# Expert loop of the MoE layer: initial credits for the output-buffer semaphores `y_a`, `y_d` and `y_st`, with the wait thresholds re-based on all engines

A Trainium2 kernel in raw Bass, reviewed for correctness before it was run.

## The reference

~~~python
import math
import jax, jax.numpy as jnp
from jax import lax
import numpy as np
D_MODEL = 1024
BATCH = 1
SEQ = 128
DEPTH = 2
DEC_BATCH = 1
DEC_SEQ = 256
PAST_LEN = 128
GRID_W = 64
N_EVEN = (DEPTH + 1) // 2
N_ODD = DEPTH // 2
LRU_WIDTH = D_MODEL // 2
LRU_HEADS = 8
LRU_BLOCK = LRU_WIDTH // LRU_HEADS
LRU_C = 8.0
LRU_CONV = 4
SC_WIDTH = D_MODEL // 2
SC_CONV = 3
IN_WIDTH = 2 * LRU_WIDTH + 3 * SC_WIDTH
N_HEADS = 16
HEAD_DIM = D_MODEL // N_HEADS
WIN_R = 8
WIN_C = 16
Q_BLOCK = 128
D_FF = 2816
N_EXPERTS = 8
TOP_K = 2
EPS = 1e-6
NEG_INF = -1e30
kernel_name = "hybrid_diffusion_rglru_shortconv_natten_moe_step"
def rmsnorm(x, g):
    xf = x.astype(jnp.float32)
    y = xf * lax.rsqrt(jnp.mean(xf * xf, axis=-1, keepdims=True) + EPS)
    return (y * g.astype(jnp.float32)).astype(x.dtype)
def adaln(cond, w_mod_l, b_mod_l):
    mod = jax.nn.silu(cond) @ w_mod_l + b_mod_l
    return jnp.split(mod[:, None, :], 6, axis=-1)
def modulate(x, shift, scale):
    return x * (1 + scale) + shift
def depthwise_conv(x, w, b, pad_left):
    k_w = w.shape[0]
    seq = x.shape[1]
    xp = jnp.pad(x, ((0, 0), (pad_left, k_w - 1 - pad_left), (0, 0)))
    y = b + xp[:, 0:seq] * w[0]
    for k in range(1, k_w):
        y = y + xp[:, k:k + seq] * w[k]
    return y
def block_diag(x, w, b):
    bsz, seq = x.shape[0], x.shape[1]
    xh = x.reshape(bsz, seq, LRU_HEADS, LRU_BLOCK)
    return jnp.einsum('blhi,hij->blhj', xh, w).reshape(bsz, seq, LRU_WIDTH) + b
def linear_scan(a, b, h0, reverse):
    edge = -1 if reverse else 0
    b = b.at[:, edge].add(a[:, edge] * h0)
    def combine(left, right):
        a_l, b_l = left
        a_r, b_r = right
        return a_l * a_r, a_r * b_l + b_r
    _, h = lax.associative_scan(combine, (a, b), axis=1, reverse=reverse)
    return h
def rg_lru(xc, wa, ba, wx, bx, lam, h0, reverse):
    xf = xc.astype(jnp.float32)
    r = jax.nn.sigmoid(block_diag(xc, wa, ba)).astype(jnp.float32)
    i = jax.nn.sigmoid(block_diag(xc, wx, bx)).astype(jnp.float32)
    log_a = -LRU_C * r * jax.nn.softplus(-lam.astype(jnp.float32))
    a = jnp.exp(log_a)
    b = jnp.sqrt(-jnp.expm1(2.0 * log_a)) * (i * xf)
    return linear_scan(a, b, h0.astype(jnp.float32), reverse)
def recurrent_conv_mixer(hn, p, i, h0):
    r_w, s_w = LRU_WIDTH, SC_WIDTH
    proj = hn @ p['w_in'][i]
    x_lru, g_lru, b_sc, c_sc, v_sc = jnp.split(proj, [r_w, 2 * r_w, 2 * r_w + s_w, 2 * r_w + 2 * s_w], axis=-1)
    xc = depthwise_conv(x_lru, p['lru_conv_w'][i], p['lru_conv_b'][i], LRU_CONV // 2)
    h_f = rg_lru(xc, p['lru_wa'][i, 0], p['lru_ba'][i, 0], p['lru_wx'][i, 0], p['lru_bx'][i, 0],
                 p['lru_lam'][i, 0], h0[:, 0], False)
    h_b = rg_lru(xc, p['lru_wa'][i, 1], p['lru_ba'][i, 1], p['lru_wx'][i, 1], p['lru_bx'][i, 1],
                 p['lru_lam'][i, 1], h0[:, 1], True)
    y_lru = (h_f + h_b).astype(hn.dtype) * jax.nn.gelu(g_lru)
    y_sc = b_sc * depthwise_conv(c_sc * v_sc, p['sc_conv_w'][i], p['sc_conv_b'][i], SC_CONV // 2)
    out = jnp.concatenate([y_lru, y_sc], axis=-1) @ p['w_out'][i]
    return out, h_f, h_b
def qkv_heads(hn, w_qkv_l):
    bsz, seq = hn.shape[0], hn.shape[1]
    qkv = (hn @ w_qkv_l).reshape(bsz, seq, 3, N_HEADS, HEAD_DIM).transpose(2, 0, 3, 1, 4)
    return qkv[0], qkv[1], qkv[2]
def merge_heads(o):
    bsz, _, seq, _ = o.shape
    return o.transpose(0, 2, 1, 3).reshape(bsz, seq, D_MODEL)
def context_attention(q, k, v):
    bsz, heads, seq, dh = q.shape
    n_blk = seq // Q_BLOCK
    qb = jnp.moveaxis((q * (dh ** -0.5)).reshape(bsz, heads, n_blk, Q_BLOCK, dh), 2, 0)
    def one_block(q_blk):
        s = jnp.einsum('bhqd,bhkd->bhqk', q_blk, k).astype(jnp.float32)
        pr = jax.nn.softmax(s, axis=-1).astype(v.dtype)
        return jnp.einsum('bhqk,bhkd->bhqd', pr, v)
    o = lax.map(one_block, qb)
    return jnp.moveaxis(o, 0, 2).reshape(bsz, heads, seq, dh)
def neighbourhood_attention(q, k, v, k_ctx, v_ctx, rpb_l):
    bsz, heads, n_tok, dh = q.shape
    rows = n_tok // GRID_W
    kr = min(WIN_R, rows)
    kc = WIN_C
    r_idx = jnp.arange(rows)
    col = jnp.arange(GRID_W)
    row_start = jnp.clip(r_idx - kr // 2, 0, rows - kr)
    key_rows = row_start[:, None] + jnp.arange(kr)
    col_start = jnp.clip(col - kc // 2, 0, GRID_W - kc)
    col_mask = (col[None, :] >= col_start[:, None]) & (col[None, :] < col_start[:, None] + kc)
    dr = key_rows - r_idx[:, None] + (WIN_R - 1)
    dc = jnp.clip(col[None, :] - col[:, None], -(kc - 1), kc - 1) + (WIN_C - 1)
    bias = rpb_l[:, dr[:, None, :, None], dc[None, :, None, :]]
    qg = (q * (dh ** -0.5)).reshape(bsz, heads, rows, GRID_W, dh)
    kg = k.reshape(bsz, heads, rows, GRID_W, dh)[:, :, key_rows]
    vg = v.reshape(bsz, heads, rows, GRID_W, dh)[:, :, key_rows]
    s_win = jnp.einsum('bhrqd,bhrkwd->bhrqkw', qg, kg).astype(jnp.float32) + bias.astype(jnp.float32)
    s_win = jnp.where(col_mask[:, None, :], s_win, NEG_INF).reshape(bsz, heads, rows, GRID_W, kr * GRID_W)
    s_ctx = jnp.einsum('bhrqd,bhld->bhrql', qg, k_ctx).astype(jnp.float32)
    pr = jax.nn.softmax(jnp.concatenate([s_win, s_ctx], axis=-1), axis=-1).astype(v.dtype)
    p_win = pr[..., :kr * GRID_W].reshape(bsz, heads, rows, GRID_W, kr, GRID_W)
    p_ctx = pr[..., kr * GRID_W:]
    o = (jnp.einsum('bhrqkw,bhrkwd->bhrqd', p_win, vg)
         + jnp.einsum('bhrql,bhld->bhrqd', p_ctx, v_ctx))
    return o.reshape(bsz, heads, n_tok, dh)
def swiglu(x, wg, wu, wd):
    return (jax.nn.silu(x @ wg) * (x @ wu)) @ wd
def moe(x, w_router_l, wg, wu, wd):
    logits = (x @ w_router_l).astype(jnp.float32)
    top_v, top_i = lax.top_k(logits, TOP_K)
    gates = jax.nn.softmax(top_v, axis=-1)
    combine = jnp.sum(jax.nn.one_hot(top_i, N_EXPERTS, dtype=jnp.float32) * gates[..., None], axis=-2)
    combine = combine.astype(x.dtype)
    out = jnp.zeros_like(x)
    for e in range(N_EXPERTS):
        out = out + combine[..., e:e + 1] * swiglu(x, wg[e], wu[e], wd[e])
    return out
def channel_mixer(hn, p, l):
    idx = l // 2
    if l % 2 == 0:
        return swiglu(hn, p['ffn_w_gate'][idx], p['ffn_w_up'][idx], p['ffn_w_down'][idx])
    return moe(hn, p['w_router'][idx], p['moe_w_gate'][idx], p['moe_w_up'][idx], p['moe_w_down'][idx])
def context_pass(x, c_ctx, p):
    cond = c_ctx[None, :]
    lru_states, ks, vs = [], [], []
    for l in range(DEPTH):
        idx = l // 2
        sh1, sc1, g1, sh2, sc2, g2 = adaln(cond, p['w_mod'][l], p['b_mod'][l])
        hn = modulate(rmsnorm(x, p['norm1_g'][l]), sh1, sc1)
        if l % 2 == 0:
            h0 = jnp.zeros((x.shape[0], 2, LRU_WIDTH), jnp.float32)
            mix, h_f, h_b = recurrent_conv_mixer(hn, p, idx, h0)
            lru_states.append(jnp.stack([h_f[:, -1], h_b[:, 0]], axis=1).astype(x.dtype))
        else:
            q, k, v = qkv_heads(hn, p['w_qkv'][idx])
            mix = merge_heads(context_attention(q, k, v)) @ p['w_o'][idx]
            ks.append(k)
            vs.append(v)
        x = x + g1 * mix
        hn = modulate(rmsnorm(x, p['norm2_g'][l]), sh2, sc2)
        x = x + g2 * channel_mixer(hn, p, l)
    y = rmsnorm(x, p['final_g'])
    return y, jnp.stack(lru_states, axis=1), jnp.stack(ks, axis=1), jnp.stack(vs, axis=1)
def denoise_pass(x, c, state_lru, cache_k, cache_v, p):
    for l in range(DEPTH):
        idx = l // 2
        sh1, sc1, g1, sh2, sc2, g2 = adaln(c, p['w_mod'][l], p['b_mod'][l])
        hn = modulate(rmsnorm(x, p['norm1_g'][l]), sh1, sc1)
        if l % 2 == 0:
            mix, _, _ = recurrent_conv_mixer(hn, p, idx, state_lru[:, idx])
        else:
            q, k, v = qkv_heads(hn, p['w_qkv'][idx])
            o = neighbourhood_attention(q, k, v, cache_k[:, idx], cache_v[:, idx], p['rpb'][idx])
            mix = merge_heads(o) @ p['w_o'][idx]
        x = x + g1 * mix
        hn = modulate(rmsnorm(x, p['norm2_g'][l]), sh2, sc2)
        x = x + g2 * channel_mixer(hn, p, l)
    return rmsnorm(x, p['final_g'])
def setup_inputs(seed: int = 0) -> dict:
    key = jax.random.key(seed)
    k = jax.random.split(key, 33)
    def nrm(i, shape, scale=1.0):
        return jax.random.normal(k[i], shape, jnp.float32) * scale
    d, f = D_MODEL, D_FF
    a_c = jax.random.uniform(k[21], (N_EVEN, 2, LRU_WIDTH), jnp.float32, 0.9, 0.999)
    sig = a_c ** (1.0 / LRU_C)
    lru_lam = jnp.log(sig) - jnp.log1p(-sig)
    mix_w = LRU_WIDTH + SC_WIDTH
    return {
        'x_prompt': nrm(0, (BATCH, SEQ, d)),
        'x_sample': nrm(1, (DEC_BATCH, DEC_SEQ, d)),
        'state_lru': nrm(2, (DEC_BATCH, N_EVEN, 2, LRU_WIDTH), 0.5),
        'cache_k': nrm(3, (DEC_BATCH, N_ODD, N_HEADS, PAST_LEN, HEAD_DIM)),
        'cache_v': nrm(4, (DEC_BATCH, N_ODD, N_HEADS, PAST_LEN, HEAD_DIM)),
        'c': nrm(5, (DEC_BATCH, d)),
        'c_ctx': nrm(6, (d,)),
        'norm1_g': 1.0 + nrm(7, (DEPTH, d), 0.05),
        'norm2_g': 1.0 + nrm(8, (DEPTH, d), 0.05),
        'w_mod': nrm(9, (DEPTH, d, 6 * d), 0.5 * d ** -0.5),
        'b_mod': nrm(10, (DEPTH, 6 * d), 0.02),
        'w_in': nrm(11, (N_EVEN, d, IN_WIDTH), d ** -0.5),
        'lru_conv_w': nrm(12, (N_EVEN, LRU_CONV, LRU_WIDTH), LRU_CONV ** -0.5),
        'lru_conv_b': nrm(13, (N_EVEN, LRU_WIDTH), 0.02),
        'lru_wa': nrm(14, (N_EVEN, 2, LRU_HEADS, LRU_BLOCK, LRU_BLOCK), LRU_BLOCK ** -0.5),
        'lru_ba': nrm(15, (N_EVEN, 2, LRU_WIDTH), 0.02),
        'lru_wx': nrm(16, (N_EVEN, 2, LRU_HEADS, LRU_BLOCK, LRU_BLOCK), LRU_BLOCK ** -0.5),
        'lru_bx': nrm(17, (N_EVEN, 2, LRU_WIDTH), 0.02),
        'lru_lam': lru_lam,
        'sc_conv_w': nrm(18, (N_EVEN, SC_CONV, SC_WIDTH), SC_CONV ** -0.5),
        'sc_conv_b': nrm(19, (N_EVEN, SC_WIDTH), 0.02),
        'w_out': nrm(20, (N_EVEN, mix_w, d), mix_w ** -0.5),
        'ffn_w_gate': nrm(22, (N_EVEN, d, f), d ** -0.5),
        'ffn_w_up': nrm(23, (N_EVEN, d, f), d ** -0.5),
        'ffn_w_down': nrm(24, (N_EVEN, f, d), f ** -0.5),
        'w_qkv': nrm(25, (N_ODD, d, 3 * d), d ** -0.5),
        'w_o': nrm(26, (N_ODD, d, d), d ** -0.5),
        'rpb': nrm(27, (N_ODD, N_HEADS, 2 * WIN_R - 1, 2 * WIN_C - 1), 0.2),
        'w_router': nrm(28, (N_ODD, d, N_EXPERTS), d ** -0.5),
        'moe_w_gate': nrm(29, (N_ODD, N_EXPERTS, d, f), d ** -0.5),
        'moe_w_up': nrm(30, (N_ODD, N_EXPERTS, d, f), d ** -0.5),
        'moe_w_down': nrm(31, (N_ODD, N_EXPERTS, f, d), f ** -0.5),
        'final_g': 1.0 + nrm(32, (d,), 0.05),
    }
def reference(x_prompt, x_sample, state_lru, cache_k, cache_v, c, c_ctx, norm1_g, norm2_g, w_mod, b_mod,
              w_in, lru_conv_w, lru_conv_b, lru_wa, lru_ba, lru_wx, lru_bx, lru_lam, sc_conv_w, sc_conv_b,
              w_out, ffn_w_gate, ffn_w_up, ffn_w_down, w_qkv, w_o, rpb, w_router, moe_w_gate, moe_w_up,
              moe_w_down, final_g):
    p = {
        'norm1_g': norm1_g, 'norm2_g': norm2_g, 'w_mod': w_mod, 'b_mod': b_mod,
        'w_in': w_in, 'lru_conv_w': lru_conv_w, 'lru_conv_b': lru_conv_b,
        'lru_wa': lru_wa, 'lru_ba': lru_ba, 'lru_wx': lru_wx, 'lru_bx': lru_bx, 'lru_lam': lru_lam,
        'sc_conv_w': sc_conv_w, 'sc_conv_b': sc_conv_b, 'w_out': w_out,
        'ffn_w_gate': ffn_w_gate, 'ffn_w_up': ffn_w_up, 'ffn_w_down': ffn_w_down,
        'w_qkv': w_qkv, 'w_o': w_o, 'rpb': rpb,
        'w_router': w_router, 'moe_w_gate': moe_w_gate, 'moe_w_up': moe_w_up, 'moe_w_down': moe_w_down,
        'final_g': final_g,
    }
    y_prompt, new_state_lru, new_cache_k, new_cache_v = context_pass(x_prompt, c_ctx, p)
    y_sample = denoise_pass(x_sample, c, state_lru, cache_k, cache_v, p)
    return (y_prompt, y_sample, new_state_lru, new_cache_k, new_cache_v)
_drawn_inputs = setup_inputs
def setup_inputs(seed=0):
    import zlib
    import numpy as np
    out = dict(_drawn_inputs(seed))
    spreads = {}
    factors = {'lru_ba': 8.0, 'lru_bx': 7.355, 'sc_conv_b': 7.785, 'rpb': 8.0, 'cache_k': 2.725}
    for name, (base, spread) in spreads.items():
        noise = np.random.default_rng([zlib.crc32(name.encode()), seed]).standard_normal(out[name].shape)
        drawn = base * np.exp(spread * noise) if base else spread * noise
        out[name] = __import__('jax').numpy.asarray(drawn.astype(out[name].dtype))
    for name, factor in factors.items():
        out[name] = (out[name] * factor).astype(out[name].dtype)
    return out
~~~

## The kernel before

This version passed the check below.

Parts that the change does not touch are left out, as marked.

~~~python
from contextlib import ExitStack
import numpy as np
import concourse.bass as bass
from concourse import mybir
F32 = mybir.dt.float32
I32 = mybir.dt.int32
U32 = mybir.dt.uint32
ALU = mybir.AluOpType
ACT = mybir.ActivationFunctionType
AX_X = mybir.AxisListType.X
P = 128
D = 1024
KC = D // P
T_PROMPT, T_SAMPLE = 128, 256
TILES = (T_PROMPT + T_SAMPLE) // P
GRID_W = 64
HEADS, HD = 16, 64
WIN_C, RPB_R, RPB_C = 16, 15, 31
LRU_W = 512
LC = LRU_W // P
LRU_C = 8.0
D_FF = 2816
STEPS = 11
SF = D_FF // STEPS
EXPERTS = 8
EPS = 1e-6
NEG = -1e30
GAP = 2
W = T_PROMPT + GAP + T_SAMPLE
S0 = T_PROMPT + GAP
TOK = [0, S0, S0 + P]
SLOT = 6144
SLOTS = 3
UNIT = 2048
COL = {}
# ... lines 36 to 43 left out
N_COLS = columns()
ROWS_B = N_COLS - P
C_ID, C_BEFORE, C_ONES, C_MASK, C_NEG, C_IOTA = 0, 128, 256, 384, 448, 512
C_TOKEN, C_EXP, C_ROW = C_IOTA + 384, C_IOTA + 387, C_IOTA + 395
N_CONST = C_ROW + 8
WORK = 18560
# ... lines 50 to 66 left out
def hybrid_step(nc, consts, x_prompt, x_sample, state_lru, cache_k, cache_v, c, c_ctx, norm1_g, norm2_g,
# ... lines 68 to 72 left out
    with ctx:
        def sb(name, shape, dt=F32):
            return ctx.enter_context(nc.sbuf_tensor(name, shape, dt))
        def sem(name):
            return ctx.enter_context(nc.semaphore(name))
        hn_rows = nc.dram_tensor("hn_rows", (P * TILES, D), F32, kind="Internal").ap()
        y_rows = nc.dram_tensor("y_rows", (EXPERTS * P * TILES + P, D), F32, kind="Internal").ap()
# ... lines 80 to 109 left out
        PW = W + 3
# ... lines 111 to 172 left out
        ps = ctx.enter_context(nc.psum_tensor("ps", [P, 8, 512], F32))
# ... lines 174 to 212 left out
        idx_ok, gathered, xg_turned, xgt_d, xgt_a = (
            [sem(n + k) for k in "ab"] for n in ("idx_ok", "gathered", "xg_turned", "xg_t_dve_", "xg_t_act_"))
        done, y_d, y_a, y_st = ([sem(n + k) for k in "ab"] for n in ("expert_done_", "y_dve_", "y_act_", "y_stored_"))
        collected = sem("collected")
        rounds_over = sem("stores_over")
# ... lines 218 to 223 left out
        F_IN, F_OUT, F_FFN, F_QKV, F_O, F_MOE = 0, 5, 7, 18, 24, 26
# ... lines 225 to 243 left out
        PER = [sum(1 for j in range(STEPS) if moe_slot(j) == s) for s in range(SLOTS)]
        BASE_FULL = [16 * sum(n_dma[m] for m in range(F_MOE) if m % SLOTS == s) for s in range(SLOTS)]
        PER_FREE = [sum(1 for j in range(STEPS - 1) if moe_slot(j) == s) for s in range(SLOTS)]
        BASE_FREE = [sum(frees(m) for m in range(F_MOE) if m % SLOTS == s) for s in range(SLOTS)]
# ... lines 248 to 261 left out
        IN_ORDER = [0, 3, 4, 2, 1]
        QKV_ORDER = [2, 3, 0, 1, 4, 5]
        MOD_SPLIT = [(0, 2), (2, 4), (4, 6), (6, 8), (8, 10), (10, 12)]
# ... lines 265 to 276 left out
        PB = 6
# ... lines 278 to 284 left out
        def _(sp):
# ... lines 286 to 341 left out
            sp.wait_ge(route_ok, 1)
            rounds = sp.value_load(over[0:1, 20:21], min_val=EXPERTS, max_val=2 * EXPERTS)
            with sp.Fori(1, rounds) as i:
                e = sp.snap(i % EXPERTS, min_val=0, max_val=EXPERTS - 1)
                for j in range(STEPS):
# ... lines 347 to 354 left out
        def _(pool):
# ... lines 356 to 371 left out
            pool.wait_ge(hk_st, 16 * TILES)
            rounds = pool.value_load(over[0:1, 20:21], min_val=EXPERTS, max_val=2 * EXPERTS)
            def gather(k, col):
                table = (idx_a, idx_b)[k]
# ... lines 376 to 381 left out
            for k in range(2):
                gather(k, slice(0, 1))
                pool.wait_ge(idx_ok[k], 1)
                gather_rows(k)
            with pool.Fori(0, rounds) as i:
                for k in range(2):
                    pool.wait_ge(gathered[k], i * 16 + 16)
                    pool.wait_ge(xg_turned[k], i + 1)
                    gather(k, bass.ds(i + 1, 1))
                    pool.wait_ge(idx_ok[k], i + 2)
                    pool.sem_inc(gather_go, 1)
                    gather_rows(k)
            pool.wait_ge(rounds_over, 1)
# ... lines 395 to 402 left out
        def _(act):
# ... lines 404 to 525 left out
            for j in range(STEPS):
                for k in range(TILES):
                    silu(k, j, ffn_buf)
            norm(2)
            gate_in(2)
            for n in range(16):
                if n % 2:
                    act.wait_ge(qk_ps, n + 1)
                    m = n % 8
                    if n < 8:
                        act.activation(kk_t[:, m, :], ps[:, n % 6, 0:W], ACT.Copy).then_inc(qk_ok, 1)
                    else:
                        act.activation(q_t[:, m, 0:P], ps[:, n % 6, 0:P], ACT.Copy, scale=HD ** -0.5)
                        act.activation(by_tile(q_t[:, m, S0:W]), reverse(ps[:, n % 6, S0:W]), ACT.Copy,
                                       scale=HD ** -0.5).then_inc(qk_ok, 1)
            for n in range(6):
                if n % 2:
                    act.wait_ge(v_ps, n + 1)
                    f, t = n // 3, n % 3
                    act.activation(v_tok[:, t, f * 512:(f + 1) * 512], ps[:, n, :], ACT.Copy).then_inc(v_ok, 1)
            act.wait_ge(v_ok, 3)
            act.wait_ge(v_dve_ok, 3)
            act.dma_start(new_v[0, 0].rearrange("h s d -> s h d"),
                          v_tok[:, 0, :].rearrange("p (h d) -> p h d", h=HEADS)).then_inc(st_kv, 16)
            act.wait_ge(kt_ok, 1)
            act.dma_start(new_k[0, 0].rearrange("h s d -> s h d"),
                          k_out.rearrange("p (h d) -> p h d", h=HEADS)).then_inc(st_kv, 16)
            act.wait_ge(ctx_t, 1)
            act.wait_ge(st_out, 16)
            act.activation(kc_t[:, 4:8, :], ps[:, 7, :].rearrange("p (a b) -> p a b", a=4), ACT.Copy).then_inc(ctx_ok, 1)
            for u, (t, h) in enumerate(units):
                n = 384 if t else P
                act.wait_ge(max_ok, u + 1)
                if u >= 2:
                    act.wait_ge(pt_ps, u - 1)
                act.activation(p_buf[:, u % 2, 0:n], s_buf[:, u % 2, 0:n], ACT.Exp, bias=nmx[:, u % 2, :],
                               accum_out=sums[:, t, h:h + 1]).then_inc(p_ok, 1)
                if u >= 1:
                    tp, _ = units[u - 1]
                    np_ = 384 if tp else P
                    act.wait_ge(pt_ps, u)
                    if u >= 3:
                        act.wait_ge(pv, u - 2)
                    act.activation(pt_buf[:, (u - 1) % 2, 0:np_], ps[:, 2 + (u - 1) % 2, 0:np_], ACT.Copy)\
                        .then_inc(pt_ok, 1)
            u = len(units)
            act.wait_ge(pt_ps, u)
            act.wait_ge(pv, u - 2)
            act.activation(pt_buf[:, (u - 1) % 2, 0:P], ps[:, 2 + (u - 1) % 2, 0:P], ACT.Copy).then_inc(pt_ok, 1)
            for ci in range(KC):
                if ci % 2:
                    act.wait_ge(ot_ps, ci + 1)
                    act.activation(hn_t[:, ci, 0:T_PROMPT], ps[:, ci, 0:P], ACT.Copy)
                    act.activation(by_tile(hn_t[:, ci, S0:W]), reverse(ps[:, ci, P:384]), ACT.Copy).then_inc(ot_ok, 1)
            norm(3)
            for n in range(6):
                if n % 2:
                    act.wait_ge(hk_ps, n + 1)
                    t, hf = n // 2, n % 2
                    act.activation(xn_tok[:, t, hf * 512:(hf + 1) * 512], ps[:, n, :], ACT.Copy).then_inc(hk_ok, 1)
                    act.wait_ge(hk_ok, t + 1)
                    act.wait_ge(hk_dve, t + 1)
                    act.dma_start(hn_rows[t * P:(t + 1) * P, :], xn_tok[:, t, :]).then_inc(hk_st, 16)
            act.wait_ge(st_kv, 32)
            act.dma_start(fin_b, final_g.partition_broadcast(P)).then_inc(s_fin, 16)
            act.wait_ge(top_ok, 1)
            act.activation(dv, dv, ACT.Exp).then_inc(exp_v, 1)
            gate_in(3)
            act.wait_ge(route_ok, 1)
            rounds = act.value_load(over[0:1, 20:21], min_val=EXPERTS, max_val=2 * EXPERTS)
            def turned_in(k, count):
                act.wait_ge(xg_turned[k], count)
                act.activation(xg_t[k][:, 4:8, :], ps[:, 7, :].rearrange("p (a b) -> p a b", a=4), ACT.Copy)\
                    .then_inc(xgt_a[k], 1)
            turned_in(0, 1)
            act.wait_ge(y_zero, 16 * (EXPERTS + 1))
            with act.Fori(0, rounds) as i:
                e = act.snap(i % EXPERTS, min_val=0, max_val=EXPERTS - 1)
                row = act.snap(e * (P * TILES) + (i // EXPERTS) * (2 * P), min_val=0,
                               max_val=EXPERTS * P * TILES - P)
                more = act.value_load(over[0:1, bass.ds(i, 1)])
                def moe_round(ks):
                    if 1 in ks:
                        turned_in(1, i + 1)
                    for j in range(STEPS):
                        for k in ks:
                            silu(k, i * STEPS + (STEPS + j), moe_buf)
                    turned_in(0, i + 2)
                    for k in ks:
                        act.wait_ge(y_st[k], i * 16)
                        act.wait_ge(done[k], i + 1)
                        act.activation(y_out[k][:, 512:1024], ps[:, 3 + 2 * k, :], ACT.Copy).then_inc(y_a[k], 1)
                    for k in ks:
                        act.wait_ge(y_a[k], i + 1)
                        act.wait_ge(y_d[k], i + 1)
                        act.dma_start(y_rows[bass.ds(row + P * k, P), :], y_out[k]).then_inc(y_st[k], 16)
                with act.If(more > 0):
                    moe_round((0, 1))
                with act.Else():
                    moe_round((0,))
                    act.sem_inc(xgt_a[1], 1)
                    act.sem_inc(silu_ok[1], STEPS)
                    act.sem_inc(y_a[1], 1)
                    act.sem_inc(y_st[1], 16)
                act.nop()
            act.wait_ge(y_st[0], rounds * 16)
            act.wait_ge(y_st[1], rounds * 16)
            act.sem_inc(rounds_over, 1)
            norm(4)
            for t in range(TILES):
                act.wait_ge(y_fin, t + 1)
                dst = y_prompt[0] if t == 0 else y_sample[0, (t - 1) * P:t * P, :]
                act.dma_start(dst, xn_tok[:, t, :]).then_inc(st_y, 16)
            act.wait_ge(st_y, 16 * TILES)
            act.wait_ge(st_kv, 32)
            act.wait_ge(st_out, 16)
        @block.vector
        def _(dve):
            n_chain = [0]
            def ordered(ins):
                n_chain[0] += 1
                ins.then_inc(chain_d, 1)
                dve.wait_ge(chain_d, n_chain[0])
            def col(name, n):
                return cols[:, COL[name] + n:COL[name] + n + 1]
            def mod_in(a, b, used):
                dve.wait_ge(mod_used, used)
                dve.tensor_tensor(modv[:, a:b, :], ps[:, 7, 2 * a:2 * b].rearrange("p (m g) -> p m g", g=2),
                                  cols[:, a:b].unsqueeze(2).to_broadcast([P, b - a, 2]), ALU.add).then_inc(mod_ok, 1)
            def set_gains(n):
                base = (n // 2) * 48 + (n % 2) * 24 + 8
                name = ("norm1", "norm2")[n % 2]
                g0 = COL[name] + 8 * (n // 2)
                if n:
                    dve.wait_ge(hn_act, 4 * n)
                dve.scalar_tensor_tensor(out=gains[:, :, :], in0=modv[:, base:base + 8, :], scalar=1.0,
                                         in1=cols[:, g0:g0 + 8].unsqueeze(2).to_broadcast([P, 8, 2]),
                                         op0=ALU.add, op1=ALU.mult).then_inc(gains_ok, 1)
            def norm(n):
                if n < 4:
                    set_gains(n)
                dve.wait_ge(ssq_ok, TILES * (n + 1))
                st = stats[:, n, 0:3]
                dve.tensor_scalar(st, st, 1.0 / D, EPS, ALU.mult, ALU.add).then_inc(var_ok, 1)
                dve.wait_ge(std_ok, n + 1)
                ordered(dve.reciprocal(st, st))
                if n == 4:
                    return
                for t in range(TILES):
                    dve.tensor_scalar(xn_tok[:, t, :], x[:, t, :], stats[:, n, t:t + 1], None, ALU.mult).then_inc(xn_ok, 1)
                base = (n // 2) * 48 + (n % 2) * 24
                dve.wait_ge(gains_ok, n + 1)
                for ci in range(0, KC, 2):
                    dve.wait_ge(nt_done, n * KC + ci + 1)
                    for g, (lo, hi, plo) in enumerate(((0, T_PROMPT, 0), (S0, W, P))):
                        ins = dve.tensor_scalar(hn_t[:, ci, lo:hi], ps[:, ci, plo:plo + hi - lo],
                                                gains[:, ci, g:g + 1], modv[:, base + ci, g:g + 1], ALU.mult, ALU.add)
                    ins.then_inc(hn_dve, 1)
            def gate_diagonals(n, m):
                for g in range(2):
                    if n:
                        dve.wait_ge(gb_ps, 4 * n)
                    else:
                        dve.wait_ge(mod_used, 48)
                    dve.tensor_tensor(diag[:, g], ident.unsqueeze(1).to_broadcast([P, KC, P]),
                                      modv[:, m:m + 8, g:g + 1].to_broadcast([P, KC, P]), ALU.mult).then_inc(diag_ok, 1)
            def residual(n, bank):
                dve.wait_ge(gb_ok, 4 * (n + 1))
                for t in range(TILES):
                    dve.wait_ge(out_ps, n * TILES + t + 1)
                    for hf in range(2):
                        lo, hi = hf * 512, hf * 512 + 512
                        b = ps[:, bank(t, hf), :]
                        dve.tensor_tensor(b, b, gate_b[:, min(t, 1), lo:hi], ALU.mult).then_inc(chain_d, 1)
                        n_chain[0] += 1
                    dve.wait_ge(chain_d, n_chain[0])
                    for hf in range(2):
                        lo, hi = hf * 512, hf * 512 + 512
                        ins = dve.tensor_tensor(x[:, t, lo:hi], x[:, t, lo:hi], ps[:, bank(t, hf), :], ALU.add)
                        if hf == 0:
                            n_chain[0] += 1
                            ins.then_inc(chain_d, 1)
                        else:
# ... lines 709 to 749 left out
            for d in range(2):
# ... lines 751 to 765 left out
                for m in range(LC):
# ... lines 767 to 771 left out
                    ordered(ins)
                dve.sem_inc(mix_ok, 1)
            dve.tensor_copy(st8[:, 0:LC], gr[0][:, :, T_PROMPT - 1]).then_inc(st_ok, 1)
            dve.tensor_copy(st8[:, LC:2 * LC], gr[1][:, :, 0]).then_inc(st_ok, 1)
# ... lines 776 to 830 left out
            for u, (t, h) in enumerate(units):
# ... lines 832 to 841 left out
                else:
                    dve.sem_inc(s_ok, 1)
                    dve.tensor_copy(s_buf[:, u % 2, 0:P], ps[:, u % 2, 0:P]).then_inc(s_ok, 1)
                dve.wait_ge(s_ok, 2 * u + 2)
# ... lines 846 to 853 left out
                        dve.tensor_tensor(xn_tok[:, tt, :].rearrange("p (h d) -> p h d", h=HEADS),
                                          ps[:, 4 + 2 * ti:6 + 2 * ti, :].rearrange("p a (h d) -> p (a h) d", d=HD),
                                          sums[:, tt, :].unsqueeze(2).to_broadcast([P, HEADS, HD]),
                                          ALU.mult).then_inc(o_ok, 1)
            dve.wait_ge(p_ok, len(units))
            ordered(dve.reciprocal(sums[:, 0, :], sums[:, 0, :]))
            dve.wait_ge(pv, len(units))
            dve.tensor_tensor(xn_tok[:, 0, :].rearrange("p (h d) -> p h d", h=HEADS),
                              ps[:, 4:6, :].rearrange("p a (h d) -> p (a h) d", d=HD),
                              sums[:, 0, :].unsqueeze(2).to_broadcast([P, HEADS, HD]), ALU.mult).then_inc(o_ok, 1)
            for ci in range(0, KC, 2):
                dve.wait_ge(ot_ps, ci + 1)
                dve.tensor_copy(hn_t[:, ci, 0:T_PROMPT], ps[:, ci, 0:P])
                dve.tensor_copy(by_tile(hn_t[:, ci, S0:W]), reverse(ps[:, ci, P:384])).then_inc(ot_d, 1)
            residual(2, lambda t, hf: 3 * hf + t)
            norm(3)
            for n in range(0, 6, 2):
                dve.wait_ge(hk_ps, n + 1)
                t, hf = n // 2, n % 2
                dve.tensor_copy(xn_tok[:, t, hf * 512:(hf + 1) * 512], ps[:, n, :]).then_inc(hk_dve, 1)
            dve.wait_ge(lg_ps, 1)
            dve.wait_ge(st_kv, 32)
            ordered(dve.tensor_copy(lg, ps[:, 6, 0:24].rearrange("p (t e) -> p t e", t=TILES)))
            for t in range(TILES):
                ordered(dve.max(m8[:, t, :], lg[:, t, :]))
                ordered(dve.max_index(i8[:, t, :], m8[:, t, :], lg[:, t, :]))
            dve.tensor_tensor(dv, m8[:, :, 1], m8[:, :, 0], ALU.subtract).then_inc(top_ok, 1)
            experts = k_sb[:, C_EXP:C_EXP + 8].unsqueeze(1).to_broadcast([P, TILES, EXPERTS])
            for k, oh in enumerate((oh1, oh2)):
                ordered(dve.tensor_copy(e12[:, k, :], i8[:, :, k]))
                ordered(dve.tensor_tensor(oh, experts, e12[:, k, :].unsqueeze(2).to_broadcast([P, TILES, EXPERTS]),
                                          ALU.is_equal))
            dve.tensor_tensor(mask, oh1, oh2, ALU.add).then_inc(mask_ok, 1)
            dve.wait_ge(rk_ps, 1)
            ordered(dve.tensor_copy(rank, ps[:, 7, 0:24].rearrange("p (t e) -> p t e", t=TILES)))
            dve.tensor_copy(cnt_f, ps[:, 7, 24:32]).then_inc(rk_ok, 1)
            ordered(dve.scalar_tensor_tensor(out=rankm, in0=rank, scalar=1.0, in1=mask, op0=ALU.add, op1=ALU.mult))
            ordered(dve.tensor_scalar(rankm, rankm, -1.0, None, ALU.add))
            for e in range(EXPERTS):
                if e >= 2:
                    dve.wait_ge(hot_used, e - 1)
                for t in range(TILES):
                    dve.tensor_scalar(slot_hot[:, e % 2, t, :], k_sb[:, C_IOTA:C_IOTA + 384], rankm[:, t, e:e + 1],
                                      None, ALU.is_equal).then_inc(hot_ok, 1)
            rows_e = k_sb[:, C_ROW:C_ROW + 8].unsqueeze(1).to_broadcast([P, TILES, EXPERTS])
            ordered(dve.tensor_tensor(rk_e, rank, rows_e, ALU.add))
            for k, oh in enumerate((oh1, oh2)):
                ordered(dve.tensor_tensor(pick, oh, rk_e, ALU.mult))
                ordered(dve.tensor_reduce(pos_f[:, k, :], pick, AX_X, ALU.add))
            ordered(dve.tensor_copy(pos_i[:, :], pos_f.rearrange("p k t -> p (k t)")))
            dve.wait_ge(exp_v, 1)
            ordered(dve.tensor_scalar(w12[:, 0, :], dv, 1.0, None, ALU.add))
            ordered(dve.reciprocal(w12[:, 0, :], w12[:, 0, :]))
            ordered(dve.tensor_tensor(w12[:, 1, :], w12[:, 0, :], dv, ALU.mult))
            dve.wait_ge(rk_ok, 1)
            ordered(dve.tensor_reduce(small[:, 16:17], cnt_f, AX_X, ALU.max))
            ordered(dve.tensor_scalar(small[:, 17:18], small[:, 16:17], 256.5, 8.0, ALU.is_gt, ALU.mult))
            ordered(dve.tensor_scalar(small[:, 18:19], small[:, 17:18], 8.0, None, ALU.add))
            ordered(dve.memset(over[:, :], 0))
            ordered(dve.tensor_scalar(over[0:1, 0:8], cnt_f[0:1, :], -128.0, None, ALU.add))
            ordered(dve.tensor_copy(over[0:1, 20:21], small[0:1, 18:19]))
            ordered(dve.memset(idx_a[:, :], 0))
            ordered(dve.memset(idx_b[:, :], 0))
            dve.wait_ge(hot_used, EXPERTS)
            ordered(dve.tensor_copy(idx_f, ps[:, 7, 64:88]))
            by_chunk = idx_f.rearrange("p (e c) -> p e c", c=TILES)
            ordered(dve.tensor_copy(idx_a[:, 0:8], by_chunk[:, :, 0]))
            ordered(dve.tensor_copy(idx_a[:, 8:16], by_chunk[:, :, 2]))
            ordered(dve.tensor_copy(idx_b[:, 0:8], by_chunk[:, :, 1]))
            dve.sem_inc(route_ok, 1)
            gate_diagonals(3, 48 + 40)
            rounds = dve.value_load(over[0:1, 20:21], min_val=EXPERTS, max_val=2 * EXPERTS)
            def turned_in(k, count):
                dve.wait_ge(xg_turned[k], count)
                dve.tensor_copy(xg_t[k][:, 0:4, :], ps[:, 6, :].rearrange("p (a b) -> p a b", a=4)).then_inc(xgt_d[k], 1)
            turned_in(0, 1)
            with dve.Fori(0, rounds) as i:
                more = dve.value_load(over[0:1, bass.ds(i, 1)])
                def moe_round(ks):
                    if 1 in ks:
                        turned_in(1, i + 1)
                    for j in range(STEPS):
                        for k in ks:
                            hidden(k, i * STEPS + (STEPS + j), moe_buf)
                    turned_in(0, i + 2)
                    for k in ks:
                        dve.wait_ge(y_st[k], i * 16)
                        dve.wait_ge(done[k], i + 1)
                        dve.tensor_copy(y_out[k][:, 0:512], ps[:, 2 + 2 * k, :]).then_inc(y_d[k], 1)
                with dve.If(more > 0):
                    moe_round((0, 1))
                with dve.Else():
                    moe_round((0,))
                    dve.sem_inc(xgt_d[1], 1)
                    dve.sem_inc(h_ok[1], STEPS)
                    dve.sem_inc(ht_ok[1], STEPS)
                    dve.sem_inc(y_d[1], 1)
                dve.nop()
            dve.wait_ge(gb_ok, 16)
            dve.wait_ge(collected, 16 * 2 * TILES)
            for t in range(TILES):
                a, b = got[0][:, t, :], got[1][:, t, :]
                ordered(dve.tensor_scalar(a, a, w12[:, 0, t:t + 1], None, ALU.mult))
                ordered(dve.scalar_tensor_tensor(out=a, in0=b, scalar=w12[:, 1, t:t + 1], in1=a,
                                                 op0=ALU.mult, op1=ALU.add))
                ordered(dve.tensor_tensor(a, a, gate_b[:, min(t, 1), :], ALU.mult))
                dve.tensor_tensor(x[:, t, :], x[:, t, :], a, ALU.add).then_inc(res_ok, 1)
            dve.wait_ge(res_ok, 4 * TILES)
            norm(4)
            dve.wait_ge(s_fin, 16)
            for t in range(TILES):
                dve.scalar_tensor_tensor(out=xn_tok[:, t, :], in0=x[:, t, :], scalar=stats[:, 4, t:t + 1], in1=fin_b,
                                         op0=ALU.mult, op1=ALU.mult).then_inc(y_fin, 1)
        @block.tensor
        def _(pe):
            def turn(dst, src):
                return pe.transpose(dst, src, ident[0:src.shape[0], 0:src.shape[0]])
            def norm(n):
                pe.wait_ge(xn_ok, TILES * (n + 1))
                for ci in range(KC):
                    for t in range(TILES):
                        ins = turn(ps[:, ci, t * P:(t + 1) * P], xn_tok[:, t, ci * P:(ci + 1) * P])
                    ins.then_inc(nt_done, 1)
            def hn_ready(n):
                pe.wait_ge(hn_dve, 4 * (n + 1))
                pe.wait_ge(hn_act, 4 * (n + 1))
            def spread(n):
                for g in range(2):
                    pe.wait_ge(diag_ok, 2 * n + g + 1)
                    for hf in range(2):
                        pe.matmul(ps[:, 6 - 2 * g + hf, :], ones, diag[:, g, 4 * hf:4 * hf + 4, :],
                                  start=True, stop=True).then_inc(gb_ps, 1)
            def mod_groups(lo, hi):
                with pe.Fori(lo, hi) as g:
                    for s in range(4):
                        pe.wait_ge(mod_full[s], g * 16 + 16)
                        wt = mod_slot(s).rearrange("p (k f) -> p k f", k=KC)
                        for b in range(2):
                            out = ps[:, 7, bass.ds(g * 16 + (4 * s + 2 * b), 2)]
                            for k in range(KC):
                                ins = pe.matmul(out, wt[:, k, b * P:(b + 1) * P], cond[:, k, :],
                                                start=(k == 0), stop=(k == KC - 1))
                        ins.then_inc(mod_used, 1)
            def full(n):
                pe.wait_ge(ring_full[slot_of(n)], filled(n))
            pe.wait_ge(s_const, 16)
            pe.wait_ge(s_vec, 16 * 13)
            turn(ps[:, 0, 0:P], vec_rows[:, 0, :]).then_inc(vec_t, 1)
            turn(ps[:, 0, P:P + ROWS_B], vec_rows[0:ROWS_B, 1, :]).then_inc(vec_t, 1)
            pe.wait_ge(cond_ok, 2)
            mod_groups(0, 2)
            pe.wait_ge(mod_ok, 1)
            norm(0)
            hn_ready(0)
            pe.wait_ge(gap_ok, 3)
            fill_n = {"x": 0, "c": 1, "v": 2, "b": 3, "g": 4}
            after = {"x": (2, 4), "c": (4, 6), "v": (6, 8), "b": (8, 10), "g": (10, 12)}
            for n, (kind, m, eng) in enumerate(items):
                if n >= PB:
                    pe.wait_ge(*ev_n[n - PB])
                if kind == "gate":
                    if n == first_item["gate"]:
                        pe.wait_ge(s_bd, 16 * 8)
# ... lines 1017 to 1076 left out
            for u in range(len(todo) + 1):
                if u:
                    pj_, pk = todo[u - 1]
                    turn_hidden(pk, pj_, ffn_buf)
                if u < len(todo):
                    j, k = todo[u]
# ... lines 1083 to 1085 left out
                if u:
                    if pj_ == 0 and pk:
                        pe.wait_ge(gb_ok, 8)
                    ins = down(slot_of(F_FFN + pj_), pj_, pk, pj_, ffn_buf)
                    if pj_ == STEPS - 1:
                        ins.then_inc(out_ps, 1)
                    elif pk == TILES - 1:
                        ins.then_inc(ring_free[slot_of(F_FFN + pj_)], 1)
            norm(2)
# ... lines 1095 to 1165 left out
                        ins = pe.matmul(ps[:, b0, (hp % 8) * HD:(hp % 8 + 1) * HD], pt_buf[:, w_ % 2, b * P:(b + 1) * P],
                                        vv[:, hp * HD:(hp + 1) * HD], start=(b == 0), stop=(b == len(vs) - 1))
                    ins.then_inc(pv, 1)
            pe.wait_ge(o_ok, 3)
            for ci in range(KC):
                for t in range(TILES):
                    ins = turn(ps[:, ci, t * P:(t + 1) * P], xn_tok[:, t, ci * P:(ci + 1) * P])
                ins.then_inc(ot_ps, 1)
            pe.wait_ge(ot_d, 4)
            pe.wait_ge(ot_ok, 4)
            product(2, F_O, hn_t, lambda t, f: 3 * f + t)
            norm(3)
            hn_ready(3)
            pe.wait_ge(s_router, 16)
            for t in range(TILES):
                for k in range(KC):
                    ins = pe.matmul(ps[:, 6, t * 8:(t + 1) * 8], hn_t[:, k, TOK[t]:TOK[t] + P], router[:, k, :],
                                    start=(k == 0), stop=(k == KC - 1))
            ins.then_inc(lg_ps, 1)
            for n in range(6):
                t, hf = n // 2, n % 2
                for k in range(4):
                    ins = turn(ps[:, n, k * P:(k + 1) * P], hn_t[:, 4 * hf + k, TOK[t]:TOK[t] + P])
                ins.then_inc(hk_ps, 1)
            pe.wait_ge(mask_ok, 1)
            for t in range(TILES):
                for b in range(t + 1):
                    pe.matmul(ps[:, 7, t * 8:(t + 1) * 8], before if b == t else ones, mask[:, b, :],
                              start=(b == 0), stop=(b == t))
            for b in range(TILES):
                ins = pe.matmul(ps[:, 7, 24:32], ones, mask[:, b, :], start=(b == 0), stop=(b == TILES - 1))
            ins.then_inc(rk_ps, 1)
            pe.wait_ge(rk_ok, 1)
            for e in range(EXPERTS):
                pe.wait_ge(hot_ok, TILES * (e + 1))
                for ch in range(TILES):
                    for t in range(TILES):
                        ins = pe.matmul(ps[:, 7, 64 + TILES * e + ch:65 + TILES * e + ch],
                                        slot_hot[:, e % 2, t, ch * P:(ch + 1) * P], k_sb[:, C_TOKEN + t:C_TOKEN + t + 1],
                                        start=(t == 0), stop=(t == TILES - 1))
                ins.then_inc(hot_used, 1)
            pe.wait_ge(hk_dve, 3)
            pe.wait_ge(hk_ok, 3)
            pe.wait_ge(route_ok, 1)
            spread(3)
            pe.wait_ge(gb_ok, 16)
            def turn_gathered(k, count):
                pe.wait_ge(gathered[k], count)
                for c_ in range(KC):
                    ins = turn(ps[:, 6 + c_ // 4, (c_ % 4) * P:(c_ % 4 + 1) * P], xg[k][:, c_ * P:(c_ + 1) * P])
                ins.then_inc(xg_turned[k], 1)
            turn_gathered(0, 16)
            rounds = pe.value_load(over[0:1, 20:21], min_val=EXPERTS, max_val=2 * EXPERTS)
            with pe.Fori(0, rounds) as i:
                more = pe.value_load(over[0:1, bass.ds(i, 1)])
                def moe_round(ks):
                    pe.wait_ge(xgt_d[0], i + 1)
                    pe.wait_ge(xgt_a[0], i + 1)
                    if 1 in ks:
                        turn_gathered(1, i * 16 + 16)
                    todo = [(j, k) for j in range(STEPS) for k in ks]
                    for u in range(len(todo) + 1):
                        if u:
                            pj_, pk = todo[u - 1]
                            turn_hidden(pk, i * STEPS + (STEPS + pj_), moe_buf)
                        if u < len(todo):
                            j, k = todo[u]
                            s = moe_slot(j)
                            if k == 0:
                                pe.wait_ge(ring_full[s], i * (48 * PER[s]) + (BASE_FULL[s] + 48 * (nth(j) + 1)))
                            elif j == 0:
                                pe.wait_ge(xgt_d[1], i + 1)
                                pe.wait_ge(xgt_a[1], i + 1)
                            gate_up(s, lambda c_: xg_t[k][:, c_, :], k, None)
                        if u:
                            if pj_ == 0:
                                pe.wait_ge(y_d[pk], i)
                                pe.wait_ge(y_a[pk], i)
                            ins = down(moe_slot(pj_), pj_, pk, i * STEPS + (STEPS + pj_), moe_buf)
                            if pj_ == STEPS - 1:
                                ins.then_inc(done[pk], 1)
                            elif pk == ks[-1]:
                                ins.then_inc(ring_free[moe_slot(pj_)], 1)
                            if pj_ == 5 and pk == ks[-1]:
                                turn_gathered(0, i * 16 + 32)
                with pe.If(more > 0):
                    moe_round((0, 1))
                with pe.Else():
                    moe_round((0,))
                    pe.sem_inc(xg_turned[1], 1)
                    pe.sem_inc(gu_ready[1], STEPS)
                    pe.sem_inc(h_turned[1], STEPS)
                    pe.sem_inc(done[1], 1)
                pe.nop()
_INS = ['x_prompt', 'x_sample', 'state_lru', 'cache_k', 'cache_v', 'c', 'c_ctx', 'norm1_g', 'norm2_g', 'w_mod', 'b_mod',
        'w_in', 'lru_conv_w', 'lru_conv_b', 'lru_wa', 'lru_ba', 'lru_wx', 'lru_bx', 'lru_lam', 'sc_conv_w', 'sc_conv_b',
        'w_out', 'ffn_w_gate', 'ffn_w_up', 'ffn_w_down', 'w_qkv', 'w_o', 'rpb', 'w_router', 'moe_w_gate', 'moe_w_up',
        'moe_w_down', 'final_g']
_OUTS = [(1, 128, 1024), (1, 256, 1024), (1, 1, 2, 512), (1, 1, 16, 128, 64), (1, 1, 16, 128, 64)]
def kernel(**inputs):
    import concourse.bacc as _bacc
    from concourse.bass_utils import run_bass_kernel_spmd as _run
    nc = _bacc.Bacc("TRN2", target_bir_lowering=False, num_devices=1)
    arrays = {"shape_constants_dram": shape_constants()}
    args = [nc.dram_tensor("shape_constants_dram", (P, N_CONST), F32, kind="ExternalInput").ap()]
    for name in _INS:
        a = np.ascontiguousarray(inputs[name])
        arrays[f"in_{name}_dram"] = a
        args.append(nc.dram_tensor(f"in_{name}_dram", a.shape, mybir.dt.from_np(a.dtype), kind="ExternalInput").ap())
    for i, shape in enumerate(_OUTS):
        args.append(nc.dram_tensor(f"out_{i}_dram", shape, F32, kind="ExternalOutput").ap())
    hybrid_step(nc, *args)
    r = _run(nc, [arrays], core_ids=[0])
    return tuple(r.results[0][f"out_{i}_dram"] for i in range(len(_OUTS)))
~~~

## The change

The change makes the initial free state of the expert output buffers and their PSUM banks explicit. Before the loop ACT posts one unit on each `y_a` and 16 on each `y_st`, and DVE posts one unit on each `y_d`. Every wait on these semaphores inside the loop, and the final wait for the stores, rises by the same unit. No round then starts on a wait for zero, and the first trip follows the same rule as the later ones.

~~~diff
--- before.py
+++ after.py
@@ -598,8 +598,11 @@
                 act.activation(xg_t[k][:, 4:8, :], ps[:, 7, :].rearrange("p (a b) -> p a b", a=4), ACT.Copy)\
                     .then_inc(xgt_a[k], 1)
             turned_in(0, 1)
             act.wait_ge(y_zero, 16 * (EXPERTS + 1))
+            for k in range(2):
+                act.sem_inc(y_a[k], 1)
+                act.sem_inc(y_st[k], 16)
             with act.Fori(0, rounds) as i:
                 e = act.snap(i % EXPERTS, min_val=0, max_val=EXPERTS - 1)
                 row = act.snap(e * (P * TILES) + (i // EXPERTS) * (2 * P), min_val=0,
                                max_val=EXPERTS * P * TILES - P)
@@ -611,14 +614,14 @@
                         for k in ks:
                             silu(k, i * STEPS + (STEPS + j), moe_buf)
                     turned_in(0, i + 2)
                     for k in ks:
-                        act.wait_ge(y_st[k], i * 16)
+                        act.wait_ge(y_st[k], i * 16 + 16)
                         act.wait_ge(done[k], i + 1)
                         act.activation(y_out[k][:, 512:1024], ps[:, 3 + 2 * k, :], ACT.Copy).then_inc(y_a[k], 1)
                     for k in ks:
-                        act.wait_ge(y_a[k], i + 1)
-                        act.wait_ge(y_d[k], i + 1)
+                        act.wait_ge(y_a[k], i + 2)
+                        act.wait_ge(y_d[k], i + 2)
                         act.dma_start(y_rows[bass.ds(row + P * k, P), :], y_out[k]).then_inc(y_st[k], 16)
                 with act.If(more > 0):
                     moe_round((0, 1))
                 with act.Else():
@@ -627,10 +630,10 @@
                     act.sem_inc(silu_ok[1], STEPS)
                     act.sem_inc(y_a[1], 1)
                     act.sem_inc(y_st[1], 16)
                 act.nop()
-            act.wait_ge(y_st[0], rounds * 16)
-            act.wait_ge(y_st[1], rounds * 16)
+            act.wait_ge(y_st[0], rounds * 16 + 16)
+            act.wait_ge(y_st[1], rounds * 16 + 16)
             act.sem_inc(rounds_over, 1)
             norm(4)
             for t in range(TILES):
                 act.wait_ge(y_fin, t + 1)
@@ -926,8 +929,10 @@
             def turned_in(k, count):
                 dve.wait_ge(xg_turned[k], count)
                 dve.tensor_copy(xg_t[k][:, 0:4, :], ps[:, 6, :].rearrange("p (a b) -> p a b", a=4)).then_inc(xgt_d[k], 1)
             turned_in(0, 1)
+            for k in range(2):
+                dve.sem_inc(y_d[k], 1)
             with dve.Fori(0, rounds) as i:
                 more = dve.value_load(over[0:1, bass.ds(i, 1)])
                 def moe_round(ks):
                     if 1 in ks:
@@ -936,9 +941,9 @@
                         for k in ks:
                             hidden(k, i * STEPS + (STEPS + j), moe_buf)
                     turned_in(0, i + 2)
                     for k in ks:
-                        dve.wait_ge(y_st[k], i * 16)
+                        dve.wait_ge(y_st[k], i * 16 + 16)
                         dve.wait_ge(done[k], i + 1)
                         dve.tensor_copy(y_out[k][:, 0:512], ps[:, 2 + 2 * k, :]).then_inc(y_d[k], 1)
                 with dve.If(more > 0):
                     moe_round((0, 1))
@@ -1238,10 +1243,10 @@
                                 pe.wait_ge(xgt_a[1], i + 1)
                             gate_up(s, lambda c_: xg_t[k][:, c_, :], k, None)
                         if u:
                             if pj_ == 0:
-                                pe.wait_ge(y_d[pk], i)
-                                pe.wait_ge(y_a[pk], i)
+                                pe.wait_ge(y_d[pk], i + 1)
+                                pe.wait_ge(y_a[pk], i + 1)
                             ins = down(moe_slot(pj_), pj_, pk, i * STEPS + (STEPS + pj_), moe_buf)
                             if pj_ == STEPS - 1:
                                 ins.then_inc(done[pk], 1)
                             elif pk == ks[-1]:
~~~

## The check

The check is the build for the chip, then a run in the instruction-level simulator with its race detector on. The run must end, and the outputs must be finite and agree with the reference within bounds. The ways it can end:

A. it passes
B. a data race: two accesses to the same memory (SBUF, PSUM or DRAM) that nothing orders, a PSUM bank conflict among them
C. a semaphore race: a wait that different increments can meet, or an increment or clear that is not ordered with a wait and can change what the wait sees
D. deadlock or hang: instructions wait on each other for ever, whether the build finds the cycle, the simulator stops, or the run times out
E. NaN or inf turns up in an output or on the way
F. wrong values: finite, but they differ from the reference by more than the check allows
G. a read of memory that was never written or still holds another tile's data, or an access out of bounds
H. the build refuses the kernel: no space, an operand or instruction that the hardware rules do not allow, or a check of the builder such as low-precision accumulation
I. the chip stops the program with an error

## The review, before the run

**Totals per semaphore.** `y_st[0]` starts at 16 and gains 16 per round from `act.dma_start(...).then_inc(y_st[k], 16)`. `y_st[1]` gains 16 per round from that DMA or from `act.sem_inc(y_st[1], 16)` in the Else. After R rounds both stand at 16R+16, exactly the new final wait `rounds * 16 + 16`. `y_a` and `y_d` end at R+1. With R at most 16, the largest value is 272.

**Round 0, chunk 0.**
- PE waits `y_d[0] >= 1` and `y_a[0] >= 1`, met only by the credits. The next increments need `done[0] >= 1`, which PE posts after these waits.
- DVE and ACT wait `y_st[0] >= 16`, met by ACT's credit. The first store waits for `y_d >= 2`, hence for DVE's copy, which follows DVE's own wait. No store increment can meet that wait early.
- ACT waits `y_a >= 2` and `y_d >= 2`, each the credit plus the real copy. A threshold left at `i + 1` would have released the store on the credit alone. Both lines were raised.

**Round i.** PE needs i+1, the credit plus i earlier evacuations. DVE and ACT need 16i+16, the credit plus i full stores. At i=1 the threshold is 32, so partial DMA increments above 16 cannot satisfy it. Only one store per semaphore is in flight when it is awaited, so `y_out[k]` is not overwritten early.

**Mixed If and Else rounds, chunk 1.** An Else round posts one unit on `y_a[1]` and `y_d[1]`, and 16 on `y_st[1]`. With Else in round 0 and If in round 1, PE needs 2 and has 2; the store needs 3 after the copies; `y_st[1]` needs 32 and has 32. With If then Else, ACT adds 16 while the store may still be in flight. No chunk 1 wait occurs in that Else round, and the next If needs 48, all three contributions. This pattern existed before.

**Who increments.** The `y_a` credits and activations are both ACT; the `y_d` credits and copies are both DVE. The `y_st` credits and stores are issued by ACT in order, and ACT itself waits for 16 before the first store. That store therefore cannot be confused with the credit.

**Least trusted place.** `y_st[0]` now mixes a sequencer increment with DMA increments and is nonzero at its first DMA. The Trainium skill's DMA page advises a dedicated semaphore that is zero at first use. Here the credit is a whole 16, it is complete before the DMA starts, and `y_st[1]` already received sequencer increments in the accepted version. The thresholds stay exact.

**Deadlock.** PE's round 0 wait now truly needs ACT past `act.wait_ge(y_zero, ...)`. PE already needed `silu` from ACT inside the loop, after the same wait, so no new cycle appears. ACT's and DVE's credits follow `turned_in(0, 1)`, which needs only PE's transpose before the loop.

**PSUM.** The credits do not claim that banks 2 to 5 are clean. Their earlier readers are covered by `pe.wait_ge(hk_dve, 3)`, `pe.wait_ge(hk_ok, 3)` and `pe.wait_ge(gb_ok, 16)`, all unchanged. A sequencer increment ahead of an in-flight activation therefore exposes nothing.

**Missed waits.** Every visible wait on the three names was raised. The pool engine's final gather goes through `rounds_over`, posted after the adjusted final waits. A stale wait in omitted text is the remaining doubt, but the weight loads and gathers use `ring_free`, `gathered` and `xg_turned`.

**Build and values.** `i + 2` and `i * 16 + 16` are forms already accepted elsewhere. The new `k` loops shadow nothing: `moe_round` and `turned_in` bind their own `k`. No shapes, addresses or arithmetic change.

A 92%, B 1.5%, C 3%, D 1.5%, E 0.3%, F 0.7%, G 0.3%, H 0.5%, I 0.2%.

Forecast: A

## The result

The version passed the check.

## Which parts matter

Each of these was run through the same check:

- the change without its part at lines 619 to 620 (from `act.wait_ge(y_a[k], i + 1)`) of the kernel before: failed with a data race ("RaceCondition: Single-core race (core 0) / READ(work) without proper synchronization with prior op WRITE(work) which is DVE instruction #555, but this READ is only synchronized with DVE instructions through #553. The current op is SDMA packets on HWDGE queue of Activation (qActDynamicHW) engines 0,1,2,3,4,5,6,7,8,9,10,11,12,13,14,15 (#75 on engine 0). / Prior Instruction I-2930 : DVE TensorCopy wait:S[expert_done_a]>=R[DVE_tmp_2927] out=[dt.float32@work_set+4096:[[18560, 128], [1, 512]]] in=[dt.float32@ps_set+1024:[[4096, 128], [1, 512]]]  update:S[y_dve")
- the change without its part at lines 631 to 632 (from `act.wait_ge(y_st[0], rounds * 16)`) of the kernel before: failed with a data race ("RaceCondition: Single-core race (core 0) / READ(y_rows) without proper synchronization with prior op WRITE(y_rows) that updates y_stored_a to 144, but this READ only waited on y_stored_a >= 128. Both are SDMA packets (numbered per (queue, engine) ring, over the whole run, in the order their producers registered them): prior is packets on HWDGE queue of Activation (qActDynamicHW) engines 0,1,2,3,4,5,6,7,8,9,10,11,12,13,14,15 (#83 on engine 0); current is packet #18 on SWDGE queue 0 (qPoolDynamic) engine 1: different DMA queues, and nothing but a waited se")
- the change without its part at lines 940 to 1243 (from `dve.wait_ge(y_st[k], i * 16)`) of the kernel before: failed with a data race ("RaceCondition: Single-core race (core 0) / WRITE(work) without proper synchronization with prior op READ(work) that updates y_stored_a to 32, but this WRITE only waited on y_stored_a >= 16. The prior op is SDMA packets on HWDGE queue of Activation (qActDynamicHW) engines 0,1,2,3,4,5,6,7,8,9,10,11,12,13,14,15 (#75 on engine 0). / Prior Instruction I-1606 : ACT DMACopy out=[dt.float32@y_rows_set:R[Activation_tmp_1604][[1024, 128], [1, 1024]], R64[Activation_bcreg1_lo:Activation_bcreg1_hi]] in=[dt.float32@work_set+4096:[[18560, 128], [1, 1024]], R64[Activat")

## Why

The change shifts every count by one unit. Each `y_a[k]` and `y_d[k]` starts at 1 and each `y_st[k]` at 16, and each wait rises by the same amount. It holds because no printed wait kept its old threshold. The runs with a part left out show what an old threshold does.

**Store after evacuation.** The store `act.dma_start(y_rows[bass.ds(row + P * k, P), :], y_out[k])` reads two halves. DVE's copy and ACT's activation write them. `act.wait_ge(y_d[k], i + 2)` and `act.wait_ge(y_a[k], i + 2)` count the credit, the earlier rounds and this round's copy. With both left at `i + 1`, the credit stands in for this round's copy.

That run failed: the DMA read `work` while synchronized only through DVE instruction #553, and the copy was #555. The reported copy waits on `expert_done_a`, so it belongs to chunk 0. The matching slip on ACT's half alone was not run.

**Copy after the previous store.** `dve.wait_ge(y_st[k], i * 16 + 16)` keeps DVE from refilling `y_out[k]` while its last store is still reading. On the old threshold, round 1 (i=1) waits for 16, which the credit alone meets.

That is what the third run reports: the write waited on `y_stored_a >= 16`, and the read it raced updates the semaphore to 32. Since 16 + 16 = 32, that read is chunk 0's first store. ACT's own raised wait on `y_st[k]`, which protects the other half, was not run separately.

**PSUM before the next accumulation.** PE overwrites banks 2 to 5 through `down`. `pe.wait_ge(y_d[pk], i + 1)` and its `y_a` twin make it wait for all earlier evacuations. On `i`, round 1's wait would be met by the credit alone and would no longer guarantee the evacuation. That need not be a race: in DVE's and ACT's program order `hidden` and `silu` of a round come after the previous round's evacuations, and that chain may still hold PE back; the bodies of these helpers are left out. The part at lines 940 to 1243 contains these two lines as well as DVE's wait, but the report, as far as it is printed, is about the part of `work` that the store from `y_out` reads. No run isolates PE's pair.

**Collection after the last store.** `act.sem_inc(rounds_over, 1)` lets the Pool engine read `y_rows` back. The old wait, `rounds * 16`, is met one store early. That run reports a store that brings `y_stored_a` to 144 and a reader that waited for 128. From 128 = 16 · 8 the loop made eight rounds, and 144 = 16 + 8 · 16 is chunk 0's last store. The reader is on SWDGE queue 0.

**The credits.** They are needed as soon as the waits rise. In PE's order, the wait on `y_d[pk]` precedes the last `down`, which posts `done[pk]`. In DVE's order, `dve.wait_ge(done[k], i + 1)` precedes the copy that increments `y_d[k]`. Without the credit, PE in round 0 would wait for DVE and DVE for PE. This is by reading; a version without the credits was not run.

**Rounds without chunk 1.** The Else branch adds the same units to `y_a[1]`, `y_d[1]` and `y_st[1]` as a real round, so the offset stays one unit on any mix. An Else increment of 16 may arrive during an earlier chunk 1 store. No chunk 1 wait falls in that round, and the next asks for the full sum.

**Not settled.** The input gave eight rounds, so a second pass over the experts (up to 16 rounds) was not exercised. No report names `y_st[1]`, `y_a[1]` or `y_d[1]`, so chunk 1 rests on reading and on the clean pass, as far as the input took the If branch.

## On a chip

The DMA page of the Trainium skill states that a DMA semaphore must be 0 at its first DMA use and should be dedicated; the change departs from that, since `y_st[k]` already holds 16 from `act.sem_inc(y_st[k], 16)`. The code adds a whole multiple of 16 and issues the first store from the same engine after waiting on that value, so the thresholds stay exact by reading, but no chip run is shown.

## The review in hindsight

The forecast was right. The deciding step was to treat each credit as a possible stand-in for a real event and check every threshold against it. "A threshold left at `i + 1` would have released the store on the credit alone" is what the first run with a part left out shows. "At i=1 the threshold is 32" is the number that the third run misses by 16, and the final wait `rounds * 16 + 16` is what the second run misses.

The review worked out the PE waits for what satisfies them and for deadlock. It did not say what an unraised `pe.wait_ge(y_d[pk], i)` would do, and no run isolates it. It did check that those lines were raised, so nothing was missed. Its doubt about a stale wait in omitted text was fair, and the pass gave no sign of one.

## What to carry to other kernels

When a semaphore is given an initial credit (for a DMA semaphore, first weigh the rule under On a chip), list every wait on it on every engine, the final wait after the loop included, and raise each by the same amount. One wait left behind can be met one event early, and unless something else still orders the accesses the result is a race on the buffer that it guards. Test each threshold at the first two trips and at the last: an unraised producer-to-store wait can be met early from trip 0, an unraised buffer-reuse wait from trip 1, and an unraised final wait at the last store. Count a branch that skips the work as well, since it must post the same units.
